# A change to a kernel

A Trainium2 kernel in raw Bass. Each change is traced through the code before it is run; then its result is given, and at the end why.

## The inputs

From the reference program:

~~~python
D_MODEL = 2048
BATCH = 1
SEQ = 256
DEPTH = 1
GLA_W = 3 * D_MODEL // 8
MLSTM_W = 3 * D_MODEL // 8
SGU_W = D_MODEL - GLA_W - MLSTM_W
GLA_HEADS = 4
GLA_DV = GLA_W // GLA_HEADS
GLA_DK = GLA_DV // 2
GLA_GATE_RANK = 16
GLA_GATE_TAU = 16.0
MLSTM_HEADS = 4
MLSTM_DV = MLSTM_W // MLSTM_HEADS
MLSTM_DK = MLSTM_DV // 2
CONV_WIDTH = 4
SGU_GROUPS = 4
SGU_CH = SGU_W // SGU_GROUPS
SGU_BLOCK = 128
REC_CHUNK = 64
D_FF = -(-8 * D_MODEL // 768) * 256
EPS = 1e-6
kernel_name = "hymba_style_gla_mlstm_gmlp_hybrid"
_drawn_inputs = setup_inputs
def setup_inputs(seed: int = 0) -> dict:
    key = jax.random.key(seed)
    ks = jax.random.split(key, 20)
    L, D = DEPTH, D_MODEL
    nrm = lambda k, shape, scale: jax.random.normal(k, shape, jnp.float32) * scale
    p = sum(_proj_sizes())
    gk = GLA_HEADS * GLA_DK
    mk = MLSTM_HEADS * MLSTM_DK
    return {
        "x": nrm(ks[0], (BATCH, SEQ, D), 1.0),
        "norm_mix": 1.0 + nrm(ks[1], (L, D), 0.1),
        "w_in": nrm(ks[2], (L, D, p), D ** -0.5),
        "gla_a2": nrm(ks[3], (L, GLA_GATE_RANK, gk), GLA_GATE_RANK ** -0.5),
        "gla_ab": nrm(ks[4], (L, gk), 0.1),
        "gla_norm": 1.0 + nrm(ks[5], (L, GLA_W), 0.1),
        "ml_conv": nrm(ks[6], (L, CONV_WIDTH, 2 * mk), CONV_WIDTH ** -0.5),
        "ml_ib": nrm(ks[7], (L, MLSTM_HEADS), 0.1),
        "ml_fb": 3.0 + 3.0 * jax.random.uniform(ks[8], (L, MLSTM_HEADS), jnp.float32),
        "ml_norm": 1.0 + nrm(ks[9], (L, MLSTM_W), 0.1),
        "sgu_ln_g": 1.0 + nrm(ks[10], (L, SGU_W), 0.1),
        "sgu_ln_b": nrm(ks[11], (L, SGU_W), 0.1),
        "sgu_w": nrm(ks[12], (L, SGU_GROUPS, SGU_BLOCK, SGU_BLOCK), SGU_BLOCK ** -0.5),
        "sgu_b": 1.0 + nrm(ks[13], (L, SGU_GROUPS, SGU_BLOCK), 0.1),
        "w_out": nrm(ks[14], (L, D, D), D ** -0.5),
        "norm_ffn": 1.0 + nrm(ks[15], (L, D), 0.1),
        "w_gu": nrm(ks[16], (L, D, 2 * D_FF), D ** -0.5),
        "w_down": nrm(ks[17], (L, D_FF, D), D_FF ** -0.5),
        "norm_final": 1.0 + nrm(ks[18], (D,), 0.1),
    }
def setup_inputs(seed=0):
    import zlib
    import numpy as np
    out = dict(_drawn_inputs(seed))
    spreads = {}
    factors = {'gla_ab': 3.929, 'ml_ib': 64.0, 'sgu_ln_b': 2.737}
    for name, (base, spread) in spreads.items():
        noise = np.random.default_rng([zlib.crc32(name.encode()), seed]).standard_normal(out[name].shape)
        drawn = base * np.exp(spread * noise) if base else spread * noise
        out[name] = __import__('jax').numpy.asarray(drawn.astype(out[name].dtype))
    for name, factor in factors.items():
        out[name] = (out[name] * factor).astype(out[name].dtype)
    return out
~~~

## The kernel

This version passes the check below. Parts that the changes do not touch are left out, as marked.

~~~python
from contextlib import ExitStack
import concourse.bass as bass
from concourse import mybir
F32 = mybir.dt.float32
F32R = mybir.dt.float32r
I8 = mybir.dt.int8
ALU = mybir.AluOpType
ACT = mybir.ActivationFunctionType
AX_X = mybir.AxisListType.X
P = 128
D = 2048
T = 256
NB = T // P
H = 4
DV = 192
DK = 96
AW = H * DV
CW = D - 2 * AW
RANK = 16
TAU = 16.0
FF = 5632
EPS = 1e-6
KC = D // P
FC = FF // P
GW = 512
UC = 2
R = 4
# ... lines 28 to 30 left out
MQ, MK, MV, MO, MI, MF = 2320, 2704, 3088, 3856, 4624, 4628
SU, SV = 4632, 5144
IN_GROUPS = [(GQ, GW, 0), (GW, GW, GW), (2048, 272, 2048), (1024, GW, 1024), (1536, GW, 1536),
             (MQ, GW, MQ), (MQ + GW, GW, MQ + GW), (MO + GW, 264, MO + GW),
             (SV, GW, 0), (SU, GW, MQ), (MQ + 1024, GW, MQ + 1024), (MO, GW, MO)]
TOKW = 4632
UPG = KC // UC
UPD = FC // UC
NG_IN, NG_OUT, NG_FF, NG_DN = len(IN_GROUPS), D // GW, FF // GW, D // GW
U_OUT = NG_IN * UPG
U_FF = U_OUT + NG_OUT * UPG
U_DN = U_FF + NG_FF * 2 * UPG
MIX_A, MIX_C, MIX_B = [0, 1, 2], [6, 7], [3, 4, 5]
LEVEL_AT, AT_O_A, AT_OT_A = 38, 70, 82
AT_IF, AT_RAW, AT_MB = 66, 74, 78
CONV_AT = [79, 84, 88, 93]
AT_V, AT_U, AT_LN, AT_MIXED, AT_OT_C = 76, 87, (83, 85), 88, 93
AT_TANH, AT_SC, AT_O_B, AT_OT_B, AT_MO = 95, 96, 99, 103, 100
MIXED_A, MIXED_C, MIXED_B = 6, 10, 16
WARM = 8
LAST = R
START_UNITS = [0, 2, 4, 5]
OUT_ORDER = [(n, k) for n in (0, 1) for k in MIX_A + MIX_C] + [(n, k) for n in (0, 1) for k in MIX_B] \
    + [(n, k) for n in (2, 3) for k in range(UPG)]
OUT_DONE = [U_OUT + max(i for i, (m, _k) in enumerate(OUT_ORDER) if m == n) + 1 for n in range(NG_OUT)]
OUT_AT = [112, 116, 123]
OUT_T_AT = [111, 115, 122]
def hybrid_layer(nc, x, norm_mix, w_in, gla_a2, gla_ab, gla_norm, ml_conv, ml_ib, ml_fb, ml_norm,
                 sgu_ln_g, sgu_ln_b, sgu_w, sgu_b, w_out, norm_ffn, w_gu, w_down, norm_final, out):
    ctx = ExitStack()
    with ctx:
        def sb(name, shape, dt=F32, where=None):
            return (where or ctx).enter_context(nc.sbuf_tensor(name, shape, dt))
        sems = {}
        def sem(name):
            if name not in sems:
                sems[name] = ctx.enter_context(nc.semaphore(name))
            return sems[name]
        raw = sb("raw", [P, R, UC * GW])
        w_hi = sb("w_hi", [P, R, UC * GW], F32R)
        w_lo = sb("w_lo", [P, R, UC * GW], F32R)
        hT_hi = sb("hT_hi", [P, KC, T], F32R)
        hT_lo = sb("hT_lo", [P, KC, T], F32R)
# ... lines 74 to 77 left out
        ss_x, ms_x, rs_x = stat[:, 0:2], stat[:, 2:4], stat[:, 4:6]
# ... lines 79 to 84 left out
        mv_c = stat[:, 78:82]
        rs_c = stat[:, 82:84]
        tot_h, tot_f = stat[:, 84:86], stat[:, 86:88]
        stat_b = sb("stat_b", [P, 72])
        aT = stat_b[:, 0:8]
        mT = stat_b[:, 8:16]
        em = stat_b[:, 16:24]
        den = stat_b[:, 24:32]
        rden = stat_b[:, 32:40]
        ss_b, ms_b, rs_b, fac_b = stat_b[:, 40:48], stat_b[:, 48:56], stat_b[:, 56:64], stat_b[:, 64:72]
        early = ExitStack()
        tok = sb("tok", [P, NB, TOKW], where=early)
        mixT_hi = sb("mixT_hi", [P, KC, T], F32R, early)
# ... lines 98 to 105 left out
        gates = sb("gates", [H, 6, T], where=early)
# ... lines 107 to 125 left out
        x1f = x1[:, :, :].rearrange("p b n -> p (b n)")
        gn_row, mn_row = x1f[:, 0:AW], x1f[:, AW:2 * AW]
        lng_row, lnb_row = x1f[:, 1536:2048], x1f[:, 2048:2560]
        sguw = x1f[:, 2560:3072].rearrange("p (g s) -> p g s", g=H)
        sguT = x1f[:, 3072:3584].rearrange("p (g s) -> p g s", g=H)
        sel = x1f[0:H, 3584:4096].rearrange("p (h n) -> p h n", h=H)
        g_dif = gwork[:, 0:H * T]
        g_q = gwork[:, H * T:H * T + H * T // 2]
        g_tmp = gwork[:, H * T:2 * H * T]
        g_k = gwork[:, 2080:2080 + H * T]
        PAD = T + 4
        def gl_u(b):
            return tok[:, b, GG:GG + GW]
        def gl_v(b):
            return tok[:, b, GV:GV + GW]
# ... lines 141 to 144 left out
        acc = ctx.enter_context(nc.psum_tensor("acc", [P, 4, GW], F32))
        mx = ctx.enter_context(nc.psum_tensor("mx", [P, 4, GW], F32))
        loaded = [sem(f"w_loaded{s}") for s in range(R)]
        hi_ready, lo_ready, unit_used = sem("w_hi_ready"), sem("w_lo_ready"), sem("unit_used")
        def weights(w, row0, c0, width):
            return w[row0:row0 + UC * P, bass.ds(c0, width)].rearrange("(k p) n -> p k n", p=P)
        block = ctx.enter_context(nc.Block())
        @block.sync
        def _(sp):
            def load(w, u, slot, row0, c0, width, first=False):
                if not first:
                    sp.wait_ge(lo_ready, u - R + 1)
                sp.dma_start(raw[:, slot, 0:UC * width].rearrange("p (k n) -> p k n", k=UC),
                             weights(w, row0, c0, width)).then_inc(loaded[slot], 16)
# ... lines 159 to 187 left out
        def _(pool):
            chain = [0]
            def link(ins):
                chain[0] += 1
                ins.then_inc(sem("pool_chain"), 1)
                pool.wait_ge(sem("pool_chain"), chain[0])
            def rsqrt_mean(dst, tmp, total, n, eps, done):
                link(pool.tensor_scalar(tmp, total, 1.0 / n, eps, ALU.mult, ALU.add))
                pool.tensor_tensor(dst, tmp, minus_half[:, 0:dst.shape[1]], ALU.pow).then_inc(done, 1)
            link(pool.memset(ident[:, :], 0.0))
            pool.affine_select(out=ident[:, :], in_=ident[:, :], compare_op=ALU.not_equal, fill=1.0, base=0,
                               pattern=[[-1, P]], channel_multiplier=1).then_inc(sem("ident_ready"), 1)
            link(pool.memset(minus_half, -0.5))
            pool.wait_ge(sem("x_loaded13"), 16)
# ... lines 202 to 208 left out
                             (gn_row, gla_norm.partition_broadcast(P)), (mn_row, ml_norm.partition_broadcast(P)),
                             (lng_row, sgu_ln_g.partition_broadcast(P)), (lnb_row, sgu_ln_b.partition_broadcast(P))):
                pool.dma_start(dst, src).then_inc(sem("small_loaded"), 16)
            link(pool.memset(sel[:, :, :], 0.0))
            pool.affine_select(out=sel[:, :, :], in_=sel[:, :, :], compare_op=ALU.not_equal, fill=1.0, base=0,
                               pattern=[[-1, H], [0, P]], channel_multiplier=1).then_inc(sem("consts"), 1)
            pool.memset(ones[:, :], 1.0).then_inc(sem("consts"), 1)
            link(pool.memset(levels[:, :, :], 1.0))
            for i in range(7):
                half = 64 >> i
                v = levels[:, i, :].rearrange("p (b r) -> p b r", r=2 * half)
# ... lines 220 to 225 left out
                                        pattern=[[2 * half, nb], [0, 2 * half]], channel_multiplier=-1))
            pool.affine_select(out=levels[:, 7, :], in_=levels[:, 7, :], compare_op=ALU.is_equal, fill=0.0, base=0,
                               pattern=[[-1, P]], channel_multiplier=1).then_inc(sem("consts"), 1)
            pool.wait_ge(sem("x_squared"), NB)
            rsqrt_mean(rs_x, ms_x, ss_x, D, EPS, sem("rs_x_ready"))
            pool.wait_ge(sem("rowsT_psum"), 1)
            pool.memset(scA[:, :, :], 0.0).then_inc(sem("consts"), 1)
            pool.memset(scB[:, :, :], 0.0).then_inc(sem("consts"), 1)
            pool.memset(g_k, 0.0).then_inc(sem("consts"), 1)
            pool.wait_ge(sem("sguw_loaded"), 16)
            pool.affine_select(out=sguw, in_=sguw, compare_op=ALU.is_ge, fill=0.0, base=0,
                               pattern=[[0, H], [-1, P]], channel_multiplier=1).then_inc(sem("sguw_tril"), 1)
            pool.wait_ge(sem("gla_squared"), NB * H)
            rsqrt_mean(rs_a, ms_a, ss_a, DV, EPS, sem("rs_a_ready"))
# ... lines 240 to 243 left out
            pool.affine_select(out=scA[:, :, 0:P], in_=scA[:, :, 0:P], compare_op=ALU.is_ge, fill=0.0, base=0,
                               pattern=[[0, H], [1, P]], channel_multiplier=-1).then_inc(sem("ml_causal"), 1)
            pool.affine_select(out=scB[:, :, :], in_=scB[:, :, :], compare_op=ALU.is_ge, fill=0.0, base=0,
                               pattern=[[0, H], [1, P]], channel_multiplier=-1).then_inc(sem("ml_causal"), 1)
            pool.wait_ge(sem("ms_b_ready"), 1)
            rsqrt_mean(rs_b, ms_b, ms_b, 1, EPS, sem("rs_b_ready"))
            pool.wait_ge(sem("mix_lo"), MIXED_B)
            for b in range(NB):
                pool.dma_start(x1[:, b, :], x[b * P:(b + 1) * P, :]).then_inc(sem("x_again"), 16)
            pool.wait_ge(sem("tot_h_ready"), 1)
            rsqrt_mean(rs_h, ms_h, tot_h, D, EPS, sem("rs_h_ready"))
            pool.wait_ge(unit_used, U_FF)
            pool.dma_start(nf_row[:, :], norm_final.partition_broadcast(P)).then_inc(sem("nf_loaded"), 16)
            for b in range(NB):
# ... lines 258 to 260 left out
        def _(act):
            act.wait_ge(sem("ident_ready"), 1)
            act.activation(stat[:, 88:89], ident[:, 0:1], ACT.Copy).then_inc(sem("table_warm"), 1)
            def high(u, slot, width, uses, fresh=False):
                act.wait_ge(loaded[slot], uses)
                if not fresh:
                    act.wait_ge(unit_used, u - R + 1)
                act.activation(w_hi[:, slot, 0:UC * width], raw[:, slot, 0:UC * width], ACT.Copy)\
                   .then_inc(hi_ready, 1)
            def transposed_high(bank, c, dst, scale, done):
                for i in range(2):
                    act.activation(dst[:, c + i, :], mx[:, bank, i * T:(i + 1) * T], ACT.Copy, scale=scale(c + i))\
                       .then_inc(done, 1)
            def mix_high(batch, bank, c):
                act.wait_ge(sem("mixT_psum"), batch + 1)
                transposed_high(bank, c, mixT_hi, lambda _c: 0.5, sem("mix_hi"))
# ... lines 277 to 280 left out
                    act.wait_ge(sem("rs_x_ready"), 1)
# ... lines 282 to 289 left out
            def softplus(buf, done):
                act.activation(buf, buf, ACT.Exp, scale=-1.0).then_inc(done, 1)
                act.wait_ge(done, 1)
                act.activation(buf, buf, ACT.Ln, bias=1.0).then_inc(done, 1)
            def squares(start, v0, ss, done):
                act.wait_ge(start, 1)
                for b in range(NB):
                    for h in range(H):
                        act.activation(tok[:, b, v0 + h * DV:v0 + (h + 1) * DV],
                                       mx[:, 2 * b + h // 2, (h % 2) * DV:(h % 2 + 1) * DV], ACT.Square,
                                       accum_out=ss[:, b * H + h:b * H + h + 1]).then_inc(done, 1)
            def out_squares(n):
                for b in range(NB):
                    act.wait_ge(sem("residual_added"), 2 * n + b + 1)
                    act.activation(scA[:, 0:2, :].rearrange("p h t -> p (h t)"), x1[:, b, n * GW:(n + 1) * GW],
                                   ACT.Square, accum_out=ss_h[:, b * NG_OUT + n:b * NG_OUT + n + 1])\
                       .then_inc(sem("h_squared"), 1)
                    act.wait_ge(sem("h_squared"), 2 * n + b + 1)
            def out_high(n):
                act.wait_ge(sem("x1T_psum"), n + 1)
                for i in range(2):
                    transposed_high((n % 2) * 2 + i, 4 * n + 2 * i, hT_hi, lambda c: cols[:, KC + c:KC + c + 1],
                                    sem("h2T_hi_ready"))
# ... lines 313 to 319 left out
            for u in range(R, U_FF):
# ... lines 321 to 324 left out
                if u in (5, 6):
                    b = u - 5
                    act.activation(junk, xin[:, b, :], ACT.Square, accum_out=ss_x[:, b:b + 1])\
                       .then_inc(sem("x_squared"), 1)
                    act.wait_ge(sem("x_squared"), b + 1)
                if u == 19:
                    act.wait_ge(sem("sguT_psum"), 1)
# ... lines 332 to 358 left out
                if u == AT_RAW + 4:
                    act.wait_ge(sem("ml_raw_psum"), 1)
                    act.wait_ge(sem("ml_pad"), 1)
                    act.activation(mraw[:, 0:H, 3:3 + T], mx[0:DK, 0:2, :].rearrange("p k (h t) -> p (k h) t", t=T),
                                   ACT.Copy).then_inc(sem("ml_q_raw"), 1)
                if u == AT_MB + 4:
                    act.wait_ge(sem("ml_dif"), 2 * H + 1)
                    act.activation(scA[:, :, :], scA[:, :, :], ACT.Exp, scale=-1.0).then_inc(sem("ml_exp"), 1)
                    act.activation(scB[:, :, :], scB[:, :, :], ACT.Exp, scale=-1.0).then_inc(sem("ml_exp"), 1)
                    act.activation(em, mT, ACT.Exp, scale=-1.0).then_inc(sem("ml_em"), 1)
                if u == AT_TANH:
                    act.wait_ge(sem("ml_conv_done"), 8)
# ... lines 371 to 392 left out
                        act.activation(tok[:, b, MQ:MQ + AW], tok[:, b, MO:MO + AW], ACT.Tanh, scale=0.5)\
                           .then_inc(sem("ml_gate_tanh"), 1)
                if u == AT_O_B + 3:
                    squares(sem("ml_o"), MV, ss_b, sem("ml_squared"))
                if u == AT_OT_B + 4:
                    for i in range(3):
                        mix_high(5 + i, i, 6 + 2 * i)
# ... lines 400 to 404 left out
            def gate_tanh(used, gates_read=None):
                act.wait_ge(unit_used, used)
                if gates_read is not None:
                    act.wait_ge(sem("act_ready"), gates_read)
                for b in range(NB):
                    act.activation(gate_s[:, b, :], acc[:, b, :], ACT.Tanh, scale=half_rs_h[:, b:b + 1])\
                       .then_inc(sem("gate_tanh"), 1)
            def act_high(groups, c):
                act.wait_ge(sem("actT_psum"), groups)
                act.activation(actT_hi[:, bass.ds(c, 4), :].rearrange("p c t -> p (c t)"),
                               mx[:, 0:2, :].rearrange("p k n -> p (k n)"), ACT.Copy).then_inc(sem("act_hi"), 1)
            def gate_up(j, peeled):
                for k in range(2 * UPG):
# ... lines 418 to 431 left out
            def down_squares(n):
                for b in range(NB):
                    act.wait_ge(sem("residual_added"), 2 * NG_OUT + 2 * n + b + 1)
                    act.activation(gate_s[:, 0, :], x1[:, b, n * GW:(n + 1) * GW], ACT.Square,
                                   accum_out=ss_f[:, b * NG_DN + n:b * NG_DN + n + 1]).then_inc(sem("f_squared"), 1)
                    act.wait_ge(sem("f_squared"), 2 * n + b + 1)
# ... lines 438 to 453 left out
        def _(dve):
            chain = [0]
            def step(ins):
                chain[0] += 1
                ins.then_inc(sem("dve_chain"), 1)
            def settle():
                dve.wait_ge(sem("dve_chain"), chain[0])
            def low(u, slot, width):
                dve.wait_ge(hi_ready, u + 1)
                dve.tensor_tensor(w_lo[:, slot, 0:UC * width], raw[:, slot, 0:UC * width],
                                  w_hi[:, slot, 0:UC * width].bitcast(F32), ALU.subtract).then_inc(lo_ready, 1)
            def transposed_low(bank, c, hi, lo, scale, done):
                for i in range(2):
                    dve.scalar_tensor_tensor(out=lo[:, c + i, :], in0=mx[:, bank, i * T:(i + 1) * T], scalar=scale(c + i),
                                             in1=hi[:, c + i, :].bitcast(F32), op0=ALU.mult, op1=ALU.subtract)\
                       .then_inc(done, 1)
            def mix_low(batch, bank, c):
                dve.wait_ge(sem("mix_hi"), 2 * (batch + 1))
                transposed_low(bank, c, mixT_hi, mixT_lo, lambda _c: 0.5, sem("mix_lo"))
            dve.wait_ge(sem("colsT_psum"), 1)
            dve.tensor_copy(cols[:, 0:KC], acc[:, 2, 0:KC]).then_inc(sem("cols_ready"), 1)
            for b in range(KC // 2):
                dve.wait_ge(sem("hT_hi_ready"), 2 * (b + 1))
# ... lines 477 to 480 left out
            def gla_logsig():
                dve.wait_ge(sem("gla_pre_psum"), 1)
                dve.wait_ge(sem("rowsT_read"), 2)
                for h in range(H):
                    step(dve.tensor_scalar(cum[:, h, :], mx[0:DK, 2 + h // 2, (h % 2) * T:(h % 2 + 1) * T],
                                           cols96[:, h:h + 1], None, ALU.add))
                settle()
                step(dve.tensor_scalar(g_tmp, cumf, 0.0, None, ALU.min))
                settle()
                dve.scalar_tensor_tensor(out=g_dif, in0=g_tmp, scalar=-2.0, in1=cumf, op0=ALU.mult, op1=ALU.add)\
                   .then_inc(sem("gla_abs"), 1)
            def gla_cumulate():
                dve.wait_ge(sem("gla_sp"), 2)
                dve.wait_ge(sem("consts"), 6)
                step(dve.tensor_tensor(g_tmp, g_tmp, g_dif, ALU.subtract))
                settle()
                for h in range(H):
                    step(dve.tensor_tensor_scan(cum[:, h, :], ones[0:DK, :], g_tmp[:, h * T:(h + 1) * T], 0.0,
                                                ALU.mult, ALU.add))
                settle()
# ... lines 501 to 513 left out
            def gla_products(i):
                half = P >> i
                dve.wait_ge(sem("gla_decay"), i + 1)
                if i > 0:
                    dve.wait_ge(sem("gla_lev_psum"), i + 1)
                d, q, k, g = (t.rearrange("p (n a r) -> p n a r", a=2, r=half) for t in (g_dif, qTf, kTf, g_k))
                dve.tensor_tensor(g_q.rearrange("p (n r) -> p n r", r=half), q[:, :, 1, :], d[:, :, 1, :], ALU.mult)\
                   .then_inc(sem("gla_prod"), 1)
                dve.tensor_tensor(g[:, :, 0, :], k[:, :, 0, :], d[:, :, 0, :], ALU.mult).then_inc(sem("gla_prod"), 1)
# ... lines 523 to 535 left out
            def out_add(n):
                dve.wait_ge(unit_used, OUT_DONE[n])
                dve.wait_ge(sem("x_again"), 16 * NB)
                for b in range(NB):
                    dst = x1[:, b, n * GW:(n + 1) * GW]
                    dve.tensor_tensor(dst, acc[:, 2 * (n % 2) + b, :], dst, ALU.add).then_inc(sem("residual_added"), 1)
            def out_low(n):
                for i in range(2):
                    dve.wait_ge(sem("h2T_hi_ready"), 4 * n + 2 * i + 2)
                    transposed_low((n % 2) * 2 + i, 4 * n + 2 * i, hT_hi, hT_lo, lambda c: cols[:, KC + c:KC + c + 1],
                                   sem("h2T_lo_ready"))
            for u in range(R, U_FF):
# ... lines 548 to 555 left out
                    dve.tensor_copy(kTf, mx[0:DK, 2:4, :].rearrange("p k n -> p (k n)")).then_inc(sem("gla_kT"), 1)
                if u == 28:
                    dve.wait_ge(sem("gla_lev_psum"), 1)
                    dve.wait_ge(sem("consts"), 6)
                    for b, dst in enumerate((scA[:, :, 0:P], scB[:, :, :])):
                        dve.copy_predicated(dst, levels[:, 7, :].unsqueeze(1).to_broadcast([P, H, P]),
                                            mx[:, b, :].rearrange("p (h t) -> p h t", h=H))\
# ... lines 563 to 612 left out
                if u == AT_IF + 5:
# ... lines 614 to 621 left out
                    settle()
                    dve.tensor_tensor(gates[:, 1, :], gates[:, 4, :], gates[:, 3, :], ALU.add).then_inc(sem("ml_m"), 1)
                if u == AT_RAW + 3:
                    dve.wait_ge(sem("gla_lev_psum"), 9)
                    dve.memset(mraw[:, :, 0:3], 0.0).then_inc(sem("ml_pad"), 1)
                if u == AT_RAW + 4:
                    dve.wait_ge(sem("ml_raw_psum"), 1)
                    dve.tensor_copy(mraw[:, H:2 * H, 3:3 + T], mx[0:DK, 2:4, :].rearrange("p k (h t) -> p (k h) t", t=T))\
                       .then_inc(sem("ml_k_raw"), 1)
                if u in CONV_AT:
                    dve.wait_ge(sem("ml_q_raw"), 1)
                    dve.wait_ge(sem("ml_k_raw"), 1)
                    pair = [(c, (qT if c < H else kT)[:, c % H, :]) for c in (2 * CONV_AT.index(u), 2 * CONV_AT.index(u) + 1)]
                    for c, dst in pair:
                        step(dve.tensor_scalar(dst, mraw[:, c, 0:T], cols96[:, H + c:H + c + 1], None, ALU.mult))
                    for tap in range(1, 4):
                        for c, dst in pair:
                            dve.wait_ge(sem("dve_chain"), chain[0] - 1 if tap < 3 or c % 2 == 0 else chain[0])
                            w = cols96[:, H + 8 * tap + c:H + 8 * tap + c + 1]
                            ins = dve.scalar_tensor_tensor(out=dst, in0=mraw[:, c, tap:tap + T], scalar=w, in1=dst,
# ... lines 642 to 648 left out
                        dve.wait_ge(sem("ml_tanh"), i + 1)
                        dve.scalar_tensor_tensor(out=t, in0=gwork[:, i * H * T:(i + 1) * H * T], scalar=1.0, in1=t,
                                                 op0=ALU.add, op1=ALU.mult).then_inc(sem("ml_qk"), 1)
                if u == AT_MB + 4:
                    dve.wait_ge(sem("ml_mb_psum"), 1)
                    dve.tensor_copy(stat_b[:, 0:16], mx[:, 0, 0:16]).then_inc(sem("ml_dif"), 1)
                    dve.wait_ge(sem("ml_dif"), 1)
                    for h in range(H):
                        mb = mx[:, 2 + h // 2, (h % 2) * T:(h % 2 + 1) * T]
                        dve.tensor_scalar(scA[:, h, :], mb, aT[:, h:h + 1], 0.0, ALU.subtract, ALU.max)\
                           .then_inc(sem("ml_dif"), 1)
                        dve.tensor_scalar(scB[:, h, :], mb[:, P:T], aT[:, H + h:H + h + 1], 0.0, ALU.subtract, ALU.max)\
                           .then_inc(sem("ml_dif"), 1)
                for at, buf, col, name in ((AT_V, gl_v, 0, "v"), (AT_U, gl_u, MQ, "u")):
                    for b in range(NB):
# ... lines 664 to 714 left out
                        dve.scalar_tensor_tensor(out=tok[:, b, MO:MO + AW], in0=tok[:, b, MQ:MQ + AW], scalar=1.0,
                                                 in1=mn_row, op0=ALU.add, op1=ALU.mult).then_inc(sem("ml_gate"), 1)
                if u == AT_O_B + 3:
                    dve.wait_ge(sem("ml_squared"), NB * H)
                    dve.wait_ge(sem("ml_em"), 1)
                    dview = den.rearrange("p (k h) -> p k h", h=2)
                    step(dve.tensor_copy(dview, mx[:, :, 2 * DV:2 * DV + 2]))
                    settle()
                    step(dve.scalar_tensor_tensor(out=rden, in0=den, scalar=-1.0, in1=den, op0=ALU.mult, op1=ALU.max))
                    settle()
                    step(dve.tensor_tensor(rden, rden, em, ALU.max))
                    settle()
                    step(dve.reciprocal(rden, rden))
                    settle()
                    step(dve.tensor_tensor(ms_b, ss_b, rden, ALU.mult))
                    settle()
                    step(dve.tensor_tensor(ms_b, ms_b, rden, ALU.mult))
                    settle()
                    dve.tensor_scalar(ms_b, ms_b, 1.0 / DV, None, ALU.mult).then_inc(sem("ms_b_ready"), 1)
                    dve.wait_ge(sem("rs_b_ready"), 1)
                    step(dve.tensor_tensor(fac_b, rden, rs_b, ALU.mult))
                    settle()
                    dve.wait_ge(sem("ml_gate"), NB)
# ... lines 738 to 751 left out
            def gated(tanhs):
                for b in range(NB):
                    dve.wait_ge(sem("gate_tanh"), tanhs + b + 1)
                    dve.scalar_tensor_tensor(out=gate_s[:, b, :], in0=gate_s[:, b, :], scalar=1.0, in1=acc[:, b, :],
                                             op0=ALU.add, op1=ALU.mult).then_inc(sem("gate_used"), 1)
            def activate(used, gates_done, transposed=None):
                dve.wait_ge(unit_used, used)
                dve.wait_ge(sem("gate_used"), gates_done)
                if transposed is not None:
                    dve.wait_ge(sem("actT_psum"), transposed)
                for b in range(NB):
                    dve.scalar_tensor_tensor(out=act_tok[:, b, :], in0=acc[:, 2 + b, :], scalar=half_rs2_h[:, b:b + 1],
                                             in1=gate_s[:, b, :], op0=ALU.mult, op1=ALU.mult)\
                       .then_inc(sem("act_ready"), 1)
            def act_low(groups, c):
                dve.wait_ge(sem("act_hi"), groups)
                d = bass.ds(c, 4)
                dve.tensor_tensor(actT_lo[:, d, :].rearrange("p c t -> p (c t)"), mx[:, 0:2, :].rearrange("p k n -> p (k n)"),
                                  actT_hi[:, d, :].rearrange("p c t -> p (c t)").bitcast(F32), ALU.subtract)\
                   .then_inc(sem("act_lo"), 1)
# ... lines 772 to 798 left out
            def down_add(n, b):
                if n == NG_DN - 1 and b == 0:
                    dve.wait_ge(sem("last_block0"), 1)
                else:
                    dve.wait_ge(unit_used, U_DN + (n + 1) * UPD)
                dst = x1[:, b, n * GW:(n + 1) * GW]
                dve.tensor_tensor(dst, acc[:, 2 * (n % 2) + b, :], dst, ALU.add).then_inc(sem("residual_added"), 1)
            def norm_row(n, b):
                dve.wait_ge(sem("f_squared"), 2 * n + b + 1)
                dve.wait_ge(sem("nf_loaded"), 16)
                y = x1[:, b, n * GW:(n + 1) * GW]
                dve.tensor_tensor(y, y, nf_row[:, n * GW:(n + 1) * GW], ALU.mult).then_inc(sem("nf_times"), 1)
# ... lines 811 to 837 left out
        def _(pe):
            def transpose(dst, src, n):
                return pe.transpose(dst, src, ident[0:n, 0:n])
            def unit_block(b, slot, width, hi, lo, c, bank, first, last):
                for i in range(UC):
                    o = acc[:, bank + b, 0:width]
                    tb = slice(b * P, (b + 1) * P)
                    wh, wl = (w[:, slot, i * width:(i + 1) * width] for w in (w_hi, w_lo))
                    pe.matmul(o, hi[:, c + i, tb], wh, start=first and i == 0, stop=False)
                    pe.matmul(o, hi[:, c + i, tb], wl, start=False, stop=False)
                    ins = pe.matmul(o, lo[:, c + i, tb], wh, start=False, stop=last and i == UC - 1)
                return ins
            def unit(u, slot, *rest):
                pe.wait_ge(lo_ready, u + 1)
                for b in range(NB):
                    ins = unit_block(b, slot, *rest)
                ins.then_inc(unit_used, 1)
            pe.wait_ge(sem("ident_ready"), 1)
            def x_transposed(b):
                if b >= 4:
                    pe.wait_ge(sem("hT_lo_ready"), 2 * (b - 3))
                for t in range(NB):
                    if b % 2 == 0:
                        pe.wait_ge(sem(f"x_loaded{t}{b // 2}"), 16)
                    for i in range(2):
                        c = 2 * b + i
                        ins = transpose(mx[:, b % 4, i * T + t * P:i * T + (t + 1) * P], xin[:, t, c * P:(c + 1) * P], P)
                ins.then_inc(sem("xT_psum"), 1)
            for _ in range(WARM):
                pe.matmul(acc[:, 3, 0:P], ident[:, :], ident[:, :], start=True, stop=True)
            pe.wait_ge(sem("norm_loaded"), 16)
            transpose(acc[:, 2, 0:KC], rowsN, KC).then_inc(sem("colsT_psum"), 1)
            for b in range(4):
                x_transposed(b)
            def heads_transposed(q0, k0, done):
                for s, c0 in enumerate((q0, k0)):
                    for h in range(H):
                        for b in range(NB):
                            ins = transpose(mx[0:DK, 2 * s + h // 2, (h % 2) * T + b * P:(h % 2) * T + (b + 1) * P],
                                            tok[:, b, c0 + h * DK:c0 + (h + 1) * DK], P)
                ins.then_inc(done, 1)
            def scores(q, k, bank):
                for b in range(NB):
                    for h in range(H):
                        at = slice(h * T + b * P, h * T + (b + 1) * P)
                        ins = pe.matmul(mx[:, bank + b, h * P:(h + 1) * P], k[:, at], q[:, at], start=True, stop=True)
                return ins
            def attend(v0, with_den):
                for b in range(NB):
                    for h in range(H):
                        bank = 2 * b + h // 2
                        for lo, width, is_den in (((h % 2) * DV, DV, False), (2 * DV + h % 2, 1, True)):
                            if is_den and not with_den:
                                continue
                            o = mx[:, bank, lo:lo + width]
                            terms = [(scA[:, h, b * P:(b + 1) * P], 0)] + ([(scB[:, h, :], 1)] if b else [])
                            for n, (s, kb) in enumerate(terms):
                                v = ones[:, 0:1] if is_den else tok[:, kb, v0 + h * DV:v0 + (h + 1) * DV]
                                ins = pe.matmul(o, s, v, start=n == 0, stop=n == len(terms) - 1)
                return ins
            def mixed_transposed(banks, columns):
                for bank, c0 in zip(banks, columns):
                    for i in range(2):
                        for b in range(NB):
                            ins = transpose(mx[:, bank, i * T + b * P:i * T + (b + 1) * P],
                                            tok[:, b, c0 + i * P:c0 + (i + 1) * P], P)
                    ins.then_inc(sem("mixT_psum"), 1)
            def x1_transposed(n):
                pe.wait_ge(sem("residual_added"), 2 * (n + 1))
                if n < 2:
                    pe.wait_ge(sem("mix_lo"), MIXED_B)
                else:
                    pe.wait_ge(sem("h2T_lo_ready"), 4 * (n - 1))
                for i in range(4):
                    for b in range(NB):
                        c = 4 * n + i
                        ins = transpose(mx[:, (n % 2) * 2 + i // 2, (i % 2) * T + b * P:(i % 2) * T + (b + 1) * P],
                                        x1[:, b, c * P:(c + 1) * P], P)
                ins.then_inc(sem("x1T_psum"), 1)
            for u in range(U_FF):
                g, k = divmod(u, UPG)
                if g < NG_IN:
                    if g == 0:
                        pe.wait_ge(sem("hT_lo_ready"), UC * (k + 1))
                    if g >= 2 and k == 0:
                        pe.wait_ge(sem("in_out"), 2 * (g - 1))
                    unit(u, u % R, IN_GROUPS[g][1], hT_hi, hT_lo, UC * k, 2 * (g % 2), k == 0, k == UPG - 1)
                else:
                    i = u - U_OUT
                    n, k = OUT_ORDER[i]
                    done = [q for m, q in OUT_ORDER[:i] if m == n]
                    if not done:
                        if n < 2:
                            pe.wait_ge(sem("in_out"), 2 * (NG_IN - 1 + n))
                        else:
                            pe.wait_ge(sem("residual_added"), 2 * (n - 1))
                    pe.wait_ge(sem("mix_lo"), MIXED_A if k in MIX_A else MIXED_C if k in MIX_C else MIXED_B)
                    unit(u, u % R, GW, mixT_hi, mixT_lo, UC * k, 2 * (n % 2), not done, len(done) == UPG - 1)
                if u < 2:
# ... lines 937 to 986 left out
                if u == AT_O_A:
                    pe.wait_ge(sem("gla_pick"), 2 + 1 + 14)
                    pe.wait_ge(sem("ml_abs"), 1)
                    pe.wait_ge(sem("in_out"), 8)
                    attend(GV, False).then_inc(sem("gla_o"), 1)
                if u == AT_OT_A:
                    pe.wait_ge(sem("ml_dif"), 2 * H + 1)
                    mixed_transposed((0, 1, 2), (GG, GG + T, GG + 2 * T))
                if u == AT_IF:
                    pe.wait_ge(sem("in_out"), 16)
# ... lines 997 to 1004 left out
                if u == AT_MIXED:
                    pe.wait_ge(sem("sgu_v"), NB)
                    pe.wait_ge(sem("mix_lo"), MIXED_A)
                    for b in range(NB):
                        for h in range(H):
                            ins = pe.matmul(mx[:, b, h * P:(h + 1) * P], sguT[:, h, :], tok[:, b, h * P:(h + 1) * P],
                                            start=True, stop=True)
                    ins.then_inc(sem("sgu_psum"), 1)
                if u == AT_MB:
                    pe.wait_ge(sem("ml_m"), 1)
                    pe.wait_ge(sem("ml_q_raw"), 1)
                    pe.wait_ge(sem("ml_k_raw"), 1)
                    for h in range(H):
                        ins = pe.matmul(mx[:, 2 + h // 2, (h % 2) * T:(h % 2 + 1) * T], sel[:, h, :], gates[:, 3, :],
                                        start=True, stop=True)
                    for s, row in enumerate((5, 1)):
                        for b in range(NB):
                            ins = transpose(mx[:, 0, s * 8 + b * H:s * 8 + (b + 1) * H], gates[:, row, b * P:(b + 1) * P], H)
                    ins.then_inc(sem("ml_mb_psum"), 1)
                if u == AT_OT_C:
                    pe.wait_ge(sem("sgu_out"), NB * H)
                    pe.wait_ge(sem("ml_dif"), 1)
                    mixed_transposed((0, 1), (MQ, MQ + T))
                if u == AT_SC:
                    pe.wait_ge(sem("ml_qk"), 2)
                    pe.wait_ge(sem("ml_dif"), 2 * H + 1)
                    pe.wait_ge(sem("mix_lo"), MIXED_C)
                    for h in range(H):
                        pe.matmul(mx[:, 2 + h // 2, (h % 2) * T:(h % 2 + 1) * T], kTf[:, h * T:h * T + P],
# ... lines 1034 to 1038 left out
                if u == AT_O_B:
                    pe.wait_ge(sem("ml_scored"), 2)
                    pe.wait_ge(sem("in_out"), 22)
                    attend(MV, True).then_inc(sem("ml_o"), 1)
                if u == AT_OT_B:
                    pe.wait_ge(sem("ml_out"), NB * H)
# ... lines 1045 to 1048 left out
            def act_transposed(ready, banks_read=None):
                pe.wait_ge(sem("act_ready"), ready)
                if banks_read is not None:
                    pe.wait_ge(sem("act_lo"), banks_read)
                for i in range(4):
                    for b in range(NB):
                        ins = transpose(mx[:, i // 2, (i % 2) * T + b * P:(i % 2) * T + (b + 1) * P],
                                        act_tok[:, b, i * P:(i + 1) * P], P)
                ins.then_inc(sem("actT_psum"), 1)
            def gate_up(j, peeled, after_first=False):
                for k in range(2 * UPG):
                    if k == 0 and not peeled:
# ... lines 1061 to 1104 left out
_INS = ['x', 'norm_mix', 'w_in', 'gla_a2', 'gla_ab', 'gla_norm', 'ml_conv', 'ml_ib', 'ml_fb', 'ml_norm',
        'sgu_ln_g', 'sgu_ln_b', 'sgu_w', 'sgu_b', 'w_out', 'norm_ffn', 'w_gu', 'w_down', 'norm_final']
def kernel(**inputs):
# ... lines 1108 to 1112 left out
    for name in _INS:
# ... lines 1114 to 1117 left out
        args.append(nc.dram_tensor(f"in_{name}", a.shape, mybir.dt.from_np(a.dtype), kind="ExternalInput").ap())
    out = nc.dram_tensor("y", (T, D), F32, kind="ExternalOutput").ap()
# ... lines 1120 to 1123 left out
~~~

## The check

Each version is built for the chip and then run in the instruction-level simulator with its race detector on. The run must end, and the outputs must be finite and agree with the reference within bounds. A version can fail by a data race, a semaphore race, a deadlock, NaN or inf, wrong values, a read of memory that it has not written, or a refusal by the build. The simulator fills memory that was never written with NaN and refuses most reads of bytes that still belong to an earlier tile.

## Change 1, to the kernel above

~~~diff
--- before.py
+++ after.py
@@ -42,7 +42,7 @@
 U_DN = U_FF + NG_FF * 2 * UPG
 MIX_A, MIX_C, MIX_B = [0, 1, 2], [6, 7], [3, 4, 5]
 LEVEL_AT, AT_O_A, AT_OT_A = 38, 70, 82
-AT_IF, AT_RAW, AT_MB = 66, 74, 78
+AT_IF, AT_RAW, AT_AM, AT_MB = 66, 74, 78, 87
 CONV_AT = [79, 84, 88, 93]
 AT_V, AT_U, AT_LN, AT_MIXED, AT_OT_C = 76, 87, (83, 85), 88, 93
 AT_TANH, AT_SC, AT_O_B, AT_OT_B, AT_MO = 95, 96, 99, 103, 100
@@ -85,13 +85,14 @@
         mv_c = stat[:, 78:82]
         rs_c = stat[:, 82:84]
         tot_h, tot_f = stat[:, 84:86], stat[:, 86:88]
-        stat_b = sb("stat_b", [P, 72])
+        stat_b = sb("stat_b", [P, 80])
         aT = stat_b[:, 0:8]
         mT = stat_b[:, 8:16]
-        em = stat_b[:, 16:24]
-        den = stat_b[:, 24:32]
-        rden = stat_b[:, 32:40]
-        ss_b, ms_b, rs_b, fac_b = stat_b[:, 40:48], stat_b[:, 48:56], stat_b[:, 56:64], stat_b[:, 64:72]
+        maxT = stat_b[:, 16:24]
+        em = stat_b[:, 24:32]
+        den = stat_b[:, 32:40]
+        rden = stat_b[:, 40:48]
+        ss_b, ms_b, rs_b, fac_b = stat_b[:, 48:56], stat_b[:, 56:64], stat_b[:, 64:72], stat_b[:, 72:80]
         early = ExitStack()
         tok = sb("tok", [P, NB, TOKW], where=early)
         mixT_hi = sb("mixT_hi", [P, KC, T], F32R, early)
@@ -128,7 +129,6 @@
         lng_row, lnb_row = x1f[:, 1536:2048], x1f[:, 2048:2560]
         sguw = x1f[:, 2560:3072].rearrange("p (g s) -> p g s", g=H)
         sguT = x1f[:, 3072:3584].rearrange("p (g s) -> p g s", g=H)
-        sel = x1f[0:H, 3584:4096].rearrange("p (h n) -> p h n", h=H)
         g_dif = gwork[:, 0:H * T]
         g_q = gwork[:, H * T:H * T + H * T // 2]
         g_tmp = gwork[:, H * T:2 * H * T]
@@ -209,10 +209,9 @@
                              (gn_row, gla_norm.partition_broadcast(P)), (mn_row, ml_norm.partition_broadcast(P)),
                              (lng_row, sgu_ln_g.partition_broadcast(P)), (lnb_row, sgu_ln_b.partition_broadcast(P))):
                 pool.dma_start(dst, src).then_inc(sem("small_loaded"), 16)
-            link(pool.memset(sel[:, :, :], 0.0))
-            pool.affine_select(out=sel[:, :, :], in_=sel[:, :, :], compare_op=ALU.not_equal, fill=1.0, base=0,
-                               pattern=[[-1, H], [0, P]], channel_multiplier=1).then_inc(sem("consts"), 1)
             pool.memset(ones[:, :], 1.0).then_inc(sem("consts"), 1)
+            pool.wait_ge(sem("x_squared"), NB)
+            rsqrt_mean(rs_x, ms_x, ss_x, D, EPS, sem("rs_x_ready"))
             link(pool.memset(levels[:, :, :], 1.0))
             for i in range(7):
                 half = 64 >> i
@@ -226,8 +225,6 @@
                                         pattern=[[2 * half, nb], [0, 2 * half]], channel_multiplier=-1))
             pool.affine_select(out=levels[:, 7, :], in_=levels[:, 7, :], compare_op=ALU.is_equal, fill=0.0, base=0,
                                pattern=[[-1, P]], channel_multiplier=1).then_inc(sem("consts"), 1)
-            pool.wait_ge(sem("x_squared"), NB)
-            rsqrt_mean(rs_x, ms_x, ss_x, D, EPS, sem("rs_x_ready"))
             pool.wait_ge(sem("rowsT_psum"), 1)
             pool.memset(scA[:, :, :], 0.0).then_inc(sem("consts"), 1)
             pool.memset(scB[:, :, :], 0.0).then_inc(sem("consts"), 1)
@@ -362,7 +359,8 @@
                     act.activation(mraw[:, 0:H, 3:3 + T], mx[0:DK, 0:2, :].rearrange("p k (h t) -> p (k h) t", t=T),
                                    ACT.Copy).then_inc(sem("ml_q_raw"), 1)
                 if u == AT_MB + 4:
-                    act.wait_ge(sem("ml_dif"), 2 * H + 1)
+                    act.wait_ge(sem("ml_dif"), 2 * H)
+                    act.wait_ge(sem("ml_am"), 1)
                     act.activation(scA[:, :, :], scA[:, :, :], ACT.Exp, scale=-1.0).then_inc(sem("ml_exp"), 1)
                     act.activation(scB[:, :, :], scB[:, :, :], ACT.Exp, scale=-1.0).then_inc(sem("ml_exp"), 1)
                     act.activation(em, mT, ACT.Exp, scale=-1.0).then_inc(sem("ml_em"), 1)
@@ -491,7 +489,7 @@
                    .then_inc(sem("gla_abs"), 1)
             def gla_cumulate():
                 dve.wait_ge(sem("gla_sp"), 2)
-                dve.wait_ge(sem("consts"), 6)
+                dve.wait_ge(sem("consts"), 5)
                 step(dve.tensor_tensor(g_tmp, g_tmp, g_dif, ALU.subtract))
                 settle()
                 for h in range(H):
@@ -556,7 +554,7 @@
                     dve.tensor_copy(kTf, mx[0:DK, 2:4, :].rearrange("p k n -> p (k n)")).then_inc(sem("gla_kT"), 1)
                 if u == 28:
                     dve.wait_ge(sem("gla_lev_psum"), 1)
-                    dve.wait_ge(sem("consts"), 6)
+                    dve.wait_ge(sem("consts"), 5)
                     for b, dst in enumerate((scA[:, :, 0:P], scB[:, :, :])):
                         dve.copy_predicated(dst, levels[:, 7, :].unsqueeze(1).to_broadcast([P, H, P]),
                                             mx[:, b, :].rearrange("p (h t) -> p h t", h=H))\
@@ -649,10 +647,12 @@
                         dve.wait_ge(sem("ml_tanh"), i + 1)
                         dve.scalar_tensor_tensor(out=t, in0=gwork[:, i * H * T:(i + 1) * H * T], scalar=1.0, in1=t,
                                                  op0=ALU.add, op1=ALU.mult).then_inc(sem("ml_qk"), 1)
+                if u == AT_AM + 4:
+                    dve.wait_ge(sem("ml_am_psum"), 1)
+                    dve.tensor_copy(stat_b[:, 0:24], mx[:, 3, 0:24]).then_inc(sem("ml_am"), 1)
                 if u == AT_MB + 4:
                     dve.wait_ge(sem("ml_mb_psum"), 1)
-                    dve.tensor_copy(stat_b[:, 0:16], mx[:, 0, 0:16]).then_inc(sem("ml_dif"), 1)
-                    dve.wait_ge(sem("ml_dif"), 1)
+                    dve.wait_ge(sem("ml_am"), 1)
                     for h in range(H):
                         mb = mx[:, 2 + h // 2, (h % 2) * T:(h % 2 + 1) * T]
                         dve.tensor_scalar(scA[:, h, :], mb, aT[:, h:h + 1], 0.0, ALU.subtract, ALU.max)\
@@ -715,7 +715,7 @@
                         dve.scalar_tensor_tensor(out=tok[:, b, MO:MO + AW], in0=tok[:, b, MQ:MQ + AW], scalar=1.0,
                                                  in1=mn_row, op0=ALU.add, op1=ALU.mult).then_inc(sem("ml_gate"), 1)
                 if u == AT_O_B + 3:
-                    dve.wait_ge(sem("ml_squared"), NB * H)
+                    dve.wait_ge(sem("ml_o"), 1)
                     dve.wait_ge(sem("ml_em"), 1)
                     dview = den.rearrange("p (k h) -> p k h", h=2)
                     step(dve.tensor_copy(dview, mx[:, :, 2 * DV:2 * DV + 2]))
@@ -726,11 +726,13 @@
                     settle()
                     step(dve.reciprocal(rden, rden))
                     settle()
+                    dve.wait_ge(sem("ml_squared"), NB * H)
                     step(dve.tensor_tensor(ms_b, ss_b, rden, ALU.mult))
                     settle()
                     step(dve.tensor_tensor(ms_b, ms_b, rden, ALU.mult))
                     settle()
                     dve.tensor_scalar(ms_b, ms_b, 1.0 / DV, None, ALU.mult).then_inc(sem("ms_b_ready"), 1)
+                if u == AT_O_B + 4:
                     dve.wait_ge(sem("rs_b_ready"), 1)
                     step(dve.tensor_tensor(fac_b, rden, rs_b, ALU.mult))
                     settle()
@@ -852,6 +854,17 @@
                 for b in range(NB):
                     ins = unit_block(b, slot, *rest)
                 ins.then_inc(unit_used, 1)
+            def first_unit():
+                chunks = [(acc[:, b, 0:GW], i, slice(b * P, (b + 1) * P)) for b in range(NB) for i in range(UC)]
+                pe.wait_ge(hi_ready, 1)
+                for o, i, tb in chunks:
+                    wh = w_hi[:, 0, i * GW:(i + 1) * GW]
+                    pe.matmul(o, hT_hi[:, i, tb], wh, start=i == 0, stop=False)
+                    pe.matmul(o, hT_lo[:, i, tb], wh, start=False, stop=False)
+                pe.wait_ge(lo_ready, 1)
+                for o, i, tb in chunks:
+                    ins = pe.matmul(o, hT_hi[:, i, tb], w_lo[:, 0, i * GW:(i + 1) * GW], start=False, stop=False)
+                ins.then_inc(unit_used, 1)
             pe.wait_ge(sem("ident_ready"), 1)
             def x_transposed(b):
                 if b >= 4:
@@ -921,7 +934,10 @@
                         pe.wait_ge(sem("hT_lo_ready"), UC * (k + 1))
                     if g >= 2 and k == 0:
                         pe.wait_ge(sem("in_out"), 2 * (g - 1))
-                    unit(u, u % R, IN_GROUPS[g][1], hT_hi, hT_lo, UC * k, 2 * (g % 2), k == 0, k == UPG - 1)
+                    if u == 0:
+                        first_unit()
+                    else:
+                        unit(u, u % R, IN_GROUPS[g][1], hT_hi, hT_lo, UC * k, 2 * (g % 2), k == 0, k == UPG - 1)
                 else:
                     i = u - U_OUT
                     n, k = OUT_ORDER[i]
@@ -990,7 +1006,8 @@
                     pe.wait_ge(sem("in_out"), 8)
                     attend(GV, False).then_inc(sem("gla_o"), 1)
                 if u == AT_OT_A:
-                    pe.wait_ge(sem("ml_dif"), 2 * H + 1)
+                    pe.wait_ge(sem("ml_q_raw"), 1)
+                    pe.wait_ge(sem("ml_k_raw"), 1)
                     mixed_transposed((0, 1, 2), (GG, GG + T, GG + 2 * T))
                 if u == AT_IF:
                     pe.wait_ge(sem("in_out"), 16)
@@ -1010,24 +1027,28 @@
                             ins = pe.matmul(mx[:, b, h * P:(h + 1) * P], sguT[:, h, :], tok[:, b, h * P:(h + 1) * P],
                                             start=True, stop=True)
                     ins.then_inc(sem("sgu_psum"), 1)
+                if u == AT_AM:
+                    pe.wait_ge(sem("ml_m"), 1)
+                    pe.wait_ge(sem("ml_k_raw"), 1)
+                    for s, row in enumerate((5, 1, 3)):
+                        for b in range(NB):
+                            ins = transpose(mx[:, 3, s * 8 + b * H:s * 8 + (b + 1) * H], gates[:, row, b * P:(b + 1) * P], H)
+                    ins.then_inc(sem("ml_am_psum"), 1)
                 if u == AT_MB:
-                    pe.wait_ge(sem("ml_m"), 1)
-                    pe.wait_ge(sem("ml_q_raw"), 1)
-                    pe.wait_ge(sem("ml_k_raw"), 1)
+                    pe.wait_ge(sem("ml_am"), 1)
+                    pe.wait_ge(sem("mix_lo"), MIXED_A)
                     for h in range(H):
-                        ins = pe.matmul(mx[:, 2 + h // 2, (h % 2) * T:(h % 2 + 1) * T], sel[:, h, :], gates[:, 3, :],
-                                        start=True, stop=True)
-                    for s, row in enumerate((5, 1)):
                         for b in range(NB):
-                            ins = transpose(mx[:, 0, s * 8 + b * H:s * 8 + (b + 1) * H], gates[:, row, b * P:(b + 1) * P], H)
+                            at = (h % 2) * T + b * P
+                            ins = transpose(mx[:, 2 + h // 2, at:at + P],
+                                            maxT[:, b * H + h:b * H + h + 1].to_broadcast([P, P]), P)
                     ins.then_inc(sem("ml_mb_psum"), 1)
                 if u == AT_OT_C:
                     pe.wait_ge(sem("sgu_out"), NB * H)
-                    pe.wait_ge(sem("ml_dif"), 1)
                     mixed_transposed((0, 1), (MQ, MQ + T))
                 if u == AT_SC:
                     pe.wait_ge(sem("ml_qk"), 2)
-                    pe.wait_ge(sem("ml_dif"), 2 * H + 1)
+                    pe.wait_ge(sem("ml_dif"), 2 * H)
                     pe.wait_ge(sem("mix_lo"), MIXED_C)
                     for h in range(H):
                         pe.matmul(mx[:, 2 + h // 2, (h % 2) * T:(h % 2 + 1) * T], kTf[:, h * T:h * T + P],
~~~

### Trace

1. Hunks in order.
 - Constants: `AT_AM` = 78 is new; `AT_MB` moves 78 → 87.
 - `stat_b`: 72 → 80 columns, `maxT` added at 16:24, later names shifted by 8.
 - `sel` and its Pool memset/select are removed. The `rs_x` computation moves ahead of `levels`.
 - ACT at `AT_MB + 4`: waits become `ml_dif` 8 and `ml_am` 1.
 - `consts` waits: 6 → 5, twice.
 - DVE: copy of `mx[:, 3, 0:24]` at u = 82; the subtraction block at u = 91.
 - DVE at `AT_O_B + 3`: the first wait becomes `ml_o`, `ml_squared` moves down, and the tail moves to u = 103.
 - PE: `first_unit`, `AT_AM`, a new `AT_MB`, and changed waits at `AT_OT_A`, `AT_OT_C` and `AT_SC`.

2. `stat_b` layout: aT 0:8, mT 8:16, maxT 16:24, em 24:32, den 32:40, rden 40:48, then 48:56, 56:64, 64:72, 72:80. Nothing overlaps, and growth is 32 bytes per partition.

3. `consts`. The old increments were sel, ones, levels, scA, scB, g_k = 6. The new ones are ones, levels, scA, scB, g_k = 5. Both printed waits need all of them, and 5 is the total.

4. Does moving `rs_x` earlier lock Pool? `pool.wait_ge(sem("x_squared"), NB)` is met by ACT at u = 5 and 6, which needs `unit_used` 2 and 3. On the printed lines the early units need `ident_ready` and loads, not `levels`. `minus_half` was memset under `link` before. `ss_x` is complete at `x_squared` 2, and `link` keeps its own count. No cycle appears.

5. `first_unit`. The order `hi_ready` 1, then `lo_ready` 1, names unit 0, since `low(u)` waits `hi_ready` u+1 and `unit` waits `lo_ready` u+1. Chunks: (bank 0, i 0), (bank 0, i 1), (bank 1, i 0), (bank 1, i 1). `start` is set for i = 0, once per bank, on that bank's first matmul, so no later start clears a partial sum. The third product joins afterwards with start False. The `hT_lo_ready` 2 wait stands before the call. All six products per bank are present: hi·hi, lo·hi and hi·lo for two chunks. `unit_used` rises once, on the last matmul, and the Trainium skill's TensorE page says matmuls complete in program order.

6. `AT_AM`, u = 78. PE waits `ml_m` and `ml_k_raw`, so DVE has finished reading banks 2 and 3. Six transposes fill bank 3 columns 0:24: row 5 → 0:8, row 1 → 8:16, row 3 → 16:24. DVE at u = 82 copies them to aT, mT, maxT. Can DVE reach it? `low(82)` needs `unit_used` 79, and PE runs `AT_AM` after unit 78; its own waits come from DVE u = 71 and u = 78, which are earlier. The old code read the same three rows behind the same `ml_m`.

7. `AT_OT_A`, u = 82, writes banks 0, 1, 2. Banks 0 and 1 were last read by ACT's `ml_q_raw`, bank 2 by DVE's `ml_k_raw`; both are waited. The dropped `ml_dif` 9 also ordered DVE's GLA result in `tok`. Is that lost? `attend(GV, False)` at 70 fills all four banks and the raw transposes at 74 refill them, so DVE must have consumed the GLA output before `ml_k_raw` at 78. The GLA output lines are left out; the bank reuse places them ahead of that copy on DVE's queue, which the skill calls strict FIFO.

8. `AT_MB`, u = 87, writes banks 2 and 3. `ml_am` frees bank 3; `mix_lo` 6 means three batches of two, so bank 2 is read out. Values: the transpose of `maxT[:, c:c+1]` broadcast to [P, P] gives out[i, j] = maxT[j, c], with c = b*H + h. For h = 3, b = 1: c = 7, written to bank 3 columns 384:512. Every partition holds gate row 3 of head 3, tokens 128..255, which is what `sel` produced. A zero step along the free dimension leaves the partition dimension stepping one row, so the operand form is legal. Each transpose writes its own columns and nothing accumulates.

9. `ml_dif`: four heads times two = 8, matching the waits `2 * H`. `em` reads mT, written under `ml_am`, which ACT waits. DVE overwrites scA at u = 91 after `ml_mb_psum`, long after `attend` at 70.
 `AT_MIXED` at 88 uses banks 0 and 1, which the new `AT_MB` leaves alone, so dropping `ml_dif` 1 at `AT_OT_C` loses no bank order. `AT_SC` on banks 2 and 3 waits `ml_dif` 8, the last reads of them.

10. The tail at u = 103. `ml_out` is awaited by PE at `AT_OT_B` = 103 after unit 103, while DVE's u = 103 work needs only `unit_used` 100. `rs_b_ready` follows `ms_b_ready` from u = 102. No cycle.

11. DVE at u = 102. The old code waited `ml_squared` = 8 before anything. The new order is `ml_o`, `ml_em`, then `step(dve.tensor_copy(dview, mx[:, :, 2 * DV:2 * DV + 2]))`: columns 384:386 of all four banks, all partitions. Who else is in those banks? ACT at the same u runs `squares(sem("ml_o"), MV, ss_b, sem("ml_squared"))`, reading `mx[:, 2 * b + h // 2, ...]`, columns 0:384 of banks 0, 0, 1, 1, 2, 2, 3, 3.

12. Does anything order the two? ACT's block waits `ml_o` only. DVE waits `ml_o` and `ml_em`, the latter raised by ACT at u = 91. `low(102)` waits `hi_ready` 103, which ACT posts before its squares, not after. The `ml_squared` wait now stands after den, rden and the reciprocal. So DVE's read of banks 0..3 is unordered against all eight ACT reads.

13. Is a read against a read harmless? Columns and bytes are disjoint, so no value depends on the order. But the skill's PSUM page says that ScalarE and VectorE reads of one bank and quadrant at once raise the collision error, even on disjoint columns, and may return wrong data. Is overlap real? DVE does at least one `low` over 1024 columns after ACT's `high` before it copies; ACT spends eight activations of 192 columns, two per bank. At roughly 1 µs or more for the first and well over 2 µs for the second, the copy may fall among the squares. The removed wait was what kept them apart.

14. Do the visible neighbours allow such sharing? Raw q and k split as banks 0–1 for ACT and 2–3 for DVE; `mix_low`, `out_low`, `act_low` and `gated` each wait for ACT on the bank they read. None of these printed pairs shares a bank unordered.

15. Weighing: slots, counts, values and bank reuse elsewhere close. The remaining fault is step 12's pair, two engines in the same four PSUM banks with no order. It should be reported as a PSUM bank conflict, unless the detector ignores pairs of reads, in which case the version should pass.

Verdict before the run: it fails with a data race (chance of passing: 39 in 100).

### Result

The version failed with a data race.

~~~text
PsumBankConflict: PSUM bank conflict (core 0): DVE READ(mx) and the earlier Activation READ(mx) both use PSUM bank 4, partitions 0-31, and nothing orders them: the earlier instruction is Activation instruction #198 and engine DVE is only synchronized with Activation instructions through #196.
Prior Instruction I-1221 : ACT Activation out=[dt.float32@tok_set+3280:[[9264, 128], [1, 192]], dt.float32@stat_b_set+49:[[80, 128], [1, 1]]] in=[dt.float32@mx_set+192:[[2048, 128], [1, 192]], 0, 1, 0] func=ActivationFunctionType.Square  update:S[ml_squared]++1
Current Instruction I-2362 : DVE TensorCopy wait:S[ml_em]>=1 out=[dt.float32@stat_b_set+32:[[80, 128], [1, 8]]] in=[dt.float32@mx_set+384:[[2048, 128], [512, 4], [1, 2]]]  update:S[dve_chain]++1
~~~

## Trying a fix

Steps 11 to 13 found this fault. Activation #198 writes `stat_b` column 49, so it is the second square; I-2362 is the `dview` copy, ordered only through #196. Making the squares wait for that copy separates the reads and keeps the reciprocal ahead of `ml_squared`.

~~~diff
--- before.py
+++ after.py
@@ -392,4 +392,5 @@
                            .then_inc(sem("ml_gate_tanh"), 1)
                 if u == AT_O_B + 3:
+                    act.wait_ge(sem("ml_den_read"), 1)
                     squares(sem("ml_o"), MV, ss_b, sem("ml_squared"))
                 if u == AT_OT_B + 4:
@@ -719,6 +720,6 @@
                     dve.wait_ge(sem("ml_em"), 1)
                     dview = den.rearrange("p (k h) -> p k h", h=2)
-                    step(dve.tensor_copy(dview, mx[:, :, 2 * DV:2 * DV + 2]))
-                    settle()
+                    dve.tensor_copy(dview, mx[:, :, 2 * DV:2 * DV + 2]).then_inc(sem("ml_den_read"), 1)
+                    dve.wait_ge(sem("ml_den_read"), 1)
                     step(dve.scalar_tensor_tensor(out=rden, in0=den, scalar=-1.0, in1=den, op0=ALU.mult, op1=ALU.max))
                     settle()
~~~

All eight squares now follow the completed DVE copy, and DVE still waits for its own `den` write. The new risk is a deadlock through ACT waiting on DVE, but the copy needs only `ml_o`, `ml_em` and earlier work; the message's limit of #196, just before the squares, supports that. One more semaphore is used. A later fault hidden by this first stop remains the main doubt, although the tail's waits look complete. Chance of passing: 87 in 100.

The patched version passed the check.

The run confirms that ordering the squares behind DVE's copy removes the conflict, and that the new wait of ACT on DVE does not deadlock in the simulator; the patched version was not run on a chip. This cures the fault. It gives up the squares' start on `ml_o` alone: they now also follow DVE's copy and what stands before it on DVE's queue. The rest of the `den` chain still precedes the `ml_squared` wait.

## Why change 1 failed

The deciding rule is on the Trainium skill's PSUM page: two engines on one bank and quadrant collide, ScalarE read with VectorE read included, disjoint columns too. By that page an overlap on trn2 raises an error and mostly returns wrong data. Before the change, `dve.wait_ge(sem("ml_squared"), NB * H)` stood ahead of the copy and put it after all eight squares.

The trace in hindsight. The verdict before the run was right, and steps 11 and 12 decided it. Step 15's doubt is settled: the detector does count a pair of reads. Step 7 rests partly on the left-out GLA output lines. Step 12 and the fix rest partly on the left-out calls of `high` and `low` in the loops over `u`. Step 13's overlap is an estimate that the checker did not need. The patched version keeps the other edits of change 1 and passes, so no second fault shows in the simulator.

To carry over. When a wait is moved later or weakened so that work starts sooner, check whether it also kept two engines out of one PSUM bank and 32-partition quadrant; ScalarE and VectorE reads of disjoint columns there still need an order.
